# A change to a kernel

A Trainium2 kernel in raw Bass for eight cores. Each change is traced through the code before it is run; then its result is given, and at the end why.

## The inputs

From the reference program:

~~~python
D_MODEL = 1024
BATCH = 8
SEQ = 4096
DEPTH = 2
DEC_BATCH = 8
DEC_SEQ = 2048
PAST_LEN = 128
N_MEM = 256
D_FF = 4 * D_MODEL
CROSS_HEADS = 4
CROSS_HEAD_DIM = D_MODEL // CROSS_HEADS
S5_WIDTH = D_MODEL // 2
S5_GROUP = 16
S5_GROUPS = S5_WIDTH // S5_GROUP
S5_STATE = 64
SGU_WIDTH = D_MODEL // 2
SGU_HEADS = 4
SGU_HEAD_DIM = SGU_WIDTH // SGU_HEADS
SGU_CHUNK = 128
AB_IN = S5_WIDTH + 2 * SGU_WIDTH
AB_OUT = S5_WIDTH + SGU_WIDTH
POOL_WINDOWS = (2, 4, 8, 16)
POOL_GROUPS = len(POOL_WINDOWS)
POOL_GROUP_DIM = D_MODEL // POOL_GROUPS
N_EVEN = (DEPTH + 1) // 2
N_ODD = DEPTH // 2
EPS = 1e-6
kernel_name = "hybrid_s5_sgu_pool_macaron_encoder"
def setup_inputs(seed: int = 0) -> dict:
    key = jax.random.key(seed)
    keys = iter(jax.random.split(key, 48))
    f32 = jnp.float32
    def nrm(shape, scale):
        return jax.random.normal(next(keys), shape, f32) * scale
    def gain(shape):
        return 1.0 + 0.01 * jax.random.normal(next(keys), shape, f32)
    D, F, G, P, C = D_MODEL, D_FF, S5_GROUPS, S5_STATE, S5_GROUP
    inp = {}
    inp['x_prompt'] = nrm((BATCH, SEQ, D), 1.0)
    inp['x_sample'] = nrm((DEC_BATCH, DEC_SEQ, D), 1.0)
    inp['mem_prompt'] = nrm((BATCH, N_MEM, D), 1.0)
    inp['mem_sample'] = nrm((DEC_BATCH, N_MEM, D), 1.0)
    inp['ffn1_norm'] = gain((DEPTH, D))
    inp['ffn1_w_gate'] = nrm((DEPTH, D, F), D ** -0.5)
    inp['ffn1_w_up'] = nrm((DEPTH, D, F), D ** -0.5)
    inp['ffn1_w_down'] = nrm((DEPTH, F, D), F ** -0.5)
    inp['mix_norm'] = gain((DEPTH, D))
    inp['ab_w_in'] = nrm((N_EVEN, D, AB_IN), D ** -0.5)
    inp['s5_lambda_re'] = -0.5 + 0.01 * jax.random.normal(next(keys), (N_EVEN, 2, G, P), f32)
    inp['s5_lambda_im'] = (np.pi * jnp.arange(P, dtype=f32)
                           + 0.01 * jax.random.normal(next(keys), (N_EVEN, 2, G, P), f32))
    inp['s5_log_dt'] = jax.random.uniform(next(keys), (N_EVEN, 2, G), f32,
                                          minval=math.log(1e-3), maxval=math.log(1e-1))
    inp['s5_b_re'] = nrm((N_EVEN, 2, G, P, C), (2 * C) ** -0.5)
    inp['s5_b_im'] = nrm((N_EVEN, 2, G, P, C), (2 * C) ** -0.5)
    inp['s5_c_re'] = nrm((N_EVEN, 2, G, C, P), P ** -0.5)
    inp['s5_c_im'] = nrm((N_EVEN, 2, G, C, P), P ** -0.5)
    inp['s5_d'] = nrm((N_EVEN, S5_WIDTH), 1.0)
    inp['s5_w_glu'] = nrm((N_EVEN, S5_WIDTH, S5_WIDTH), S5_WIDTH ** -0.5)
    inp['sgu_norm_g'] = gain((N_EVEN, SGU_WIDTH))
    inp['sgu_norm_b'] = nrm((N_EVEN, SGU_WIDTH), 0.01)
    inp['sgu_w_s'] = nrm((N_EVEN, SGU_HEADS, SGU_CHUNK, SGU_CHUNK), SGU_CHUNK ** -0.5)
    inp['sgu_b_s'] = gain((N_EVEN, SGU_HEADS, SGU_CHUNK))
    inp['ab_w_out'] = nrm((N_EVEN, AB_OUT, D), AB_OUT ** -0.5)
    inp['pool_w'] = nrm((N_ODD, POOL_GROUPS, POOL_GROUP_DIM, POOL_GROUP_DIM), POOL_GROUP_DIM ** -0.5)
    inp['pool_scale'] = gain((N_ODD, D))
    inp['cross_norm'] = gain((DEPTH, D))
    inp['mem_norm'] = gain((DEPTH, D))
    inp['cross_w_q'] = nrm((DEPTH, D, D), D ** -0.5)
    inp['cross_w_kv'] = nrm((DEPTH, D, 2 * D), D ** -0.5)
    inp['cross_w_o'] = nrm((DEPTH, D, D), D ** -0.5)
    inp['ffn2_norm'] = gain((DEPTH, D))
    inp['ffn2_w_gate'] = nrm((DEPTH, D, F), D ** -0.5)
    inp['ffn2_w_up'] = nrm((DEPTH, D, F), D ** -0.5)
    inp['ffn2_w_down'] = nrm((DEPTH, F, D), F ** -0.5)
    inp['final_norm'] = gain((D,))
    return inp
~~~

## The kernel

This version passes the check below. Parts that the changes do not touch are left out, as marked.

~~~python
import math
import numpy as np
import concourse.bass as bass
import concourse.mybir as mybir
from concourse.bass_utils import run_bass_kernel_spmd
F32 = mybir.dt.float32
BF16 = mybir.dt.bfloat16
I32 = mybir.dt.int32
ALU = mybir.AluOpType
AF = mybir.ActivationFunctionType
AX = mybir.AxisListType
D = 1024
DT = 8
# ... lines 14 to 17 left out
NMEM = 256
NT = 1024
HALO = 8
XW = NT + 2 * HALO
EPS = 1e-6
RING = 16
HOLD = 8
XB = DT * XW * 4
HB = DT * NT * 2
# ... lines 27 to 29 left out
OFF_ACT = OFF_H1 + HB
NACT = 16
OFF_TMP = OFF_ACT + NACT * NT * 2
# ... lines 33 to 36 left out
TB = 16
S5C = dict(LR=0, LI=32, LDT=64, BR=96, BI=608, CR=1120, CI=1632, DL=2144, N=2176)
class Buf:
    __slots__ = ("w", "r")
    def __init__(self):
        self.w = None
        self.r = {}
# ... lines 44 to 56 left out
class KB:
    NS = 64
    def __init__(self, nc, sems):
# ... lines 60 to 63 left out
        for nm in ("pe", "act", "dve", "pool", "sp"):
# ... lines 65 to 67 left out
        self.gen = [self.new_dsem() for _ in range(16)]
# ... lines 69 to 80 left out
    def _waits(self, eng, reads, writes, extra=()):
        need = {}
        def add(tok):
# ... lines 84 to 114 left out
    def op(self, en, reads, writes, meth, **kw):
        if not self.live:
            return
        eng = self.E[en]
        self._waits(eng, reads, writes)
        eng.n += 1
        eng.prog.append(("i", meth, kw, eng.si, eng.n))
        self._commit(eng, (eng.si, eng.n), reads, writes)
    def group(self, en, reads, writes, calls):
        if not self.live:
            return
        eng = self.E[en]
        self._waits(eng, reads, writes)
        for (m, kw) in calls[:-1]:
            eng.prog.append(("i", m, kw, None, 0))
        eng.n += 1
        eng.prog.append(("i", calls[-1][0], calls[-1][1], eng.si, eng.n))
        self._commit(eng, (eng.si, eng.n), reads, writes)
    def dma(self, reads, writes, out, in_, dsem=None, q="sp", **kw):
        if not self.live:
            return
        eng = self.E[q]
        if dsem is None:
            dsem = self.gen[self.geni % len(self.gen)]
            self.geni += 1
        extra = [(dsem.si, dsem.count)] if dsem.count else []
        self._waits(eng, reads, writes, extra)
        dsem.count += 16
        eng.prog.append(("i", "dma_start", dict(out=out, in_=in_, **kw), dsem.si, dsem.count))
        self._commit(eng, (dsem.si, dsem.count), reads, writes)
# ... lines 145 to 156 left out
    def emit(self):
# ... lines 158 to 160 left out
        for eng in self.E.values():
            for it in eng.prog:
                if it[0] == "w":
                    waited.add((it[1], it[2]))
# ... lines 165 to 173 left out
        sl = self.semlist
        def replay(h, prog, attach=True):
            pend = []
            for it in prog:
# ... lines 178 to 189 left out
                ins = getattr(h, it[1])(**it[2])
                if pend:
                    ins._wait_ge(pend[-1][0], pend[-1][1])
                pend = []
                if it[3] is not None:
                    if it[3] in comp_si:
                        if (it[3], it[4]) in remap:
                            ins.then_inc(sl[it[3]], 1)
                    else:
                        ins.then_inc(sl[it[3]], 16)
# ... lines 200 to 222 left out
def pack_weights(inp):
    parts, table, base = [], {}, 0
    def add(name, arr):
# ... lines 226 to 248 left out
    for nm in VEC_NAMES:
# ... lines 250 to 277 left out
class Norm:
    def __init__(self, vname, xk, c, hk, on_done=None, gate=None, lag=16):
        self.vname, self.xk, self.c, self.hk = vname, xk, c, hk
        self.n = 0
        self.on_done, self.gate, self.lag = on_done, gate, lag
        self.on_part = None
class Prog:
    def __init__(self, NU, table):
        self.NU, self.table = NU, table
    def reset(self):
# ... lines 288 to 292 left out
        self.mmc = 0
        self.dq = []
        self.hver = {}
        self.sgi = self.sqi = self.rsi = self.pbi = 0
        self.bg_on = False
        self.dyb_b, self.xs_b = {}, {}
        self.smat_b = [Buf() for _ in range(16)]
# ... lines 300 to 305 stand in the diff
        self.xr_b = [Buf(), Buf()]
        self.xt_b = [Buf(), Buf()]
        self.wbf_b = [Buf() for _ in range(self.NU)]
        self.lnst_b = [Buf(), Buf()]
        self.kv_b = [Buf(), Buf()]
        self.ring_b = [Buf() for _ in range(RING)]
        self.psum_b = [Buf() for _ in range(8)]
        self.x_b = [[[Buf() for _ in range(2)] for _ in range(DT)] for _ in range(2)]
        self.xh_b = [Buf(), Buf()]
        self.h_b = [[[Buf() for _ in range(2)] for _ in range(DT)] for _ in range(2)]
        self.act_b = [[Buf() for _ in range(2)] for _ in range(NACT)]
        self.sq_b = [Buf() for _ in range(4)]
        self.rs_b = [Buf() for _ in range(3)]
        self.acc_b = [Buf(), Buf()]
        self.aopen = [None, None]
        self.sg_b = [Buf() for _ in range(4)]
        self.tb = [Buf() for _ in range(18)]
        self.yb_b = [[Buf() for _ in range(2)] for _ in range(4)]
        self.vln_b = [Buf() for _ in range(4)]
        self.c_b = Buf()
    def direct(self, upto):
        kb = self.kb
        while self.wissued < upto:
            k = self.wissued
            v, b = self.dst[k % len(self.dst)]
# ... lines 331 to 338 left out
    def direct_load(self):
        while self.dld < min(self.ndir, self.wissued + len(self.dst)):
# ... lines 341 to 343 left out
    def direct_store(self, k):
        self.kb.dma([self.ring_b[k % RING]], [self.wbf_b[k]], out=self.wbf[:, k * 1024:(k + 1) * 1024],
                    in_=self.ring[:, k % RING, :])
    def wnext(self, name, idx):
# ... lines 348 to 350 left out
        if self.dry:
# ... lines 352 to 354 left out
        kb = self.kb
# ... lines 356 to 358 left out
        while self.wissued < limit:
# ... lines 360 to 366 left out
            s0 = j0 % RING
            p0 = pos[sched[j0]]
            self.bg_need(p0 + n)
            kb.dma([self.wbf_b[p0 + k] for k in range(n)], [self.ring_b[s0 + k] for k in range(n)],
                   out=self.ring[:, s0:s0 + n, :],
                   in_=self.wbf[:, p0 * 1024:(p0 + n) * 1024].rearrange("p (u n) -> p u n", u=n),
                   dsem=self.ring_d[s0])
            self.wissued = j1
        assert self.wissued > i
        return i
    def av(self, dt, off_bytes, dims):
# ... lines 378 to 383 stand in the diff
        assert self.dry or i < self.wissued <= i + RING, (i, self.wissued)
        return self.ring[:, i % RING, lo:lo + n]
    def rb(self, i):
        return self.ring_b[i % RING]
    def ps(self):
        i = self.psi % self.nbank
        self.psi += 1
        return self.psum[:, i, :], self.psum_b[i]
    def build(self):
        import contextlib
        nc = bass.Bass("TRN2", target_bir_lowering=False)
# ... lines 395 to 403 left out
        self.Dz = [nc.dram_tensor(f"Dz{q}", [4, 128, TB, n // TB], BF16) for q, n in enumerate((LP, LS))]
        self.Dg = [nc.dram_tensor(f"Dg{q}", [4, TB, 128, n // TB], BF16) for q, n in enumerate((LP, LS))]
# ... lines 406 to 411 left out
        with contextlib.ExitStack() as st:
            def sb(name, shape, dt):
                return st.enter_context(nc.sbuf_tensor(name, shape, dt))
            self.ar_bf = sb("arena", [128, ARENA // 2], BF16)
            self.ar_f32 = self.ar_bf.bitcast(F32)
            self.X = [self.av(F32, o, [[XW, DT], [1, XW]]) for o in (OFF_X0, OFF_X1)]
            self.H = [self.av(BF16, o, [[NT, DT], [1, NT]]) for o in (OFF_H0, OFF_H1)]
            self.act = self.av(BF16, OFF_ACT, [[NT, NACT], [1, NT]])
            self.ring = self.av(BF16, OFF_RING, [[1024, RING], [1, 1024]])
            self.sq = sb("sq", [128, 4, 512], BF16)
            self.rs = sb("rs", [128, 3, 512], F32)
            self.acc = sb("acc", [128, 2, 512], F32)
            self.sg = sb("sg", [128, 4, 512], BF16)
            self.vecs = sb("vecs_sb", [128, len(VEC_NAMES) * 8], F32)
            self.ones = sb("ones", [128, 128], BF16)
            self.epsc = sb("epsc", [128, 1], F32)
# ... lines 428 to 437 stand in the diff
            self.wst = self.av(BF16, OFF_TMP + 16384, [[1, 512]])
            self.bsr = self.av(BF16, OFF_TMP + 17408, [[1, 512]])
            self.ybt = self.av(BF16, OFF_TMP, [[NT, 4], [1, NT]])
            self.vlnt = self.av(BF16, OFF_TMP + 8192, [[512, 4], [1, 512]])
            self.psum = st.enter_context(nc.psum_tensor("psum", [128, 8, 512], F32))
            sems = [st.enter_context(nc.semaphore(f"s{i}")) for i in range(64)]
            self.kb = KB(nc, sems)
            self.ring_d = [self.kb.new_dsem() for _ in range(RING)]
            self.sched = []
            self.dry = True
            self.reset()
            self.body()
            self.order = list(dict.fromkeys(self.sched))
# ... lines 451 to 453 left out
            self.dry = False
# ... lines 455 to 463 left out
    def xc(self, xk, d, c):
        return self.X[xk][:, d, HALO + 512 * c:HALO + 512 * c + 512]
    def hc(self, hk, d, c):
        return self.H[hk][:, d, 512 * c:512 * c + 512]
    def inherit(self, bufs, olds):
        for o in olds:
            toks = list(o.r.items()) + ([o.w] if o.w is not None else [])
            for b in bufs:
                for (si, v) in toks:
                    if b.r.get(si, 0) < v:
                        b.r[si] = v
# ... lines 475 to 480 left out
    def delay(self, n, fn):
        self.dq.append((self.mmc + n, fn))
# ... lines 483 to 510 left out
    def norm_add(self, nm, d):
        si = self.sqi % 4
        self.sqi += 1
        xb, xv = self.x_b[nm.xk][d][nm.c], self.xc(nm.xk, d, nm.c)
        a, ab = self.acc[:, nm.c, :], self.acc_b[nm.c]
        if nm.n == 0:
            assert self.aopen[nm.c] is None, (nm.vname, nm.c)
            self.aopen[nm.c] = nm
            self.kb.op("act", [xb], [ab], "activation", out=a, in_=xv, func=AF.Square)
        else:
            assert self.aopen[nm.c] is nm
            si = self.sqi % 4
            self.sqi += 1
            sv, sb = self.sq[:, si, :], self.sq_b[si]
            self.kb.op("act", [xb], [sb], "activation", out=sv, in_=xv, func=AF.Square)
            last = nm.n == DT - 1
            self.kb.op("pool", [ab, sb], [sb if last else ab], "tensor_tensor", out=sv if last else a, in0=a, in1=sv,
                       op=ALU.add)
        nm.n += 1
        if nm.n == DT:
            self.aopen[nm.c] = None
            self.delay(nm.lag, lambda: self.norm_mm(nm, si))
    def norm_mm(self, nm, si):
        pt, b = self.ps()
        self.kb.group("pe", [self.sq_b[si], self.c_b], [b],
                      [("matmul", dict(out=pt, lhsT=self.ones[:], rhs=self.sq[:, si, :], start=True, stop=True))])
        ri = self.rs_finish(pt, b, 512)
        self.delay(6, lambda: self.norm_apply(nm, ri))
    def rs_finish(self, pt, b, n):
        kb = self.kb
        ri = self.rsi
        self.rsi += 1
        kb.op("act", [b, self.c_b], [self.rs_b[ri % 3]], "activation", out=self.rs[:, ri % 3, 0:n], in_=pt[:, 0:n],
              func=AF.Ln, bias=self.epsc[:], scale=1.0 / D)
        kb.op("act", [self.rs_b[ri % 3]], [self.rs_b[ri % 3]], "activation", out=self.rs[:, ri % 3, 0:n],
              in_=self.rs[:, ri % 3, 0:n], func=AF.Exp, scale=-0.5)
        return ri
    def norm_apply(self, nm, ri, d0=0):
        if nm.gate is not None and not nm.gate():
            self.delay(8, lambda: self.norm_apply(nm, ri))
            return
        kb = self.kb
        assert self.rsi - ri <= 3, (nm.vname, ri, self.rsi)
        for d in range(d0, d0 + 2):
            xb = self.x_b[nm.xk][d][nm.c]
            if nm.hk is None:
                dst, dst_b = self.xc(nm.xk, d, nm.c), xb
            else:
                dst, dst_b = self.hc(nm.hk, d, nm.c), self.h_b[nm.hk][d][nm.c]
            kb.op("dve", [xb, self.c_b, self.rs_b[ri % 3]], [dst_b], "scalar_tensor_tensor",
                  out=dst, in0=self.xc(nm.xk, d, nm.c), scalar=self.vcol(nm.vname, d), in1=self.rs[:, ri % 3, :],
                  op0=ALU.mult, op1=ALU.mult)
        if nm.on_part is not None:
            nm.on_part(nm.c, d0)
        if d0 + 2 < DT:
            self.delay(8, lambda: self.norm_apply(nm, ri, d0 + 2))
            return
        if nm.hk is not None:
            self.hver[(nm.hk, nm.c)] = nm.vname
        if nm.on_done is not None:
            nm.on_done()
    def norms(self, vname, xk, hk, on_done=None, gate=None, lag=16):
        return [Norm(vname, xk, c, hk, None if on_done is None else (lambda c=c: on_done(c)), gate, lag)
                for c in range(2)]
    def x_add(self, pt, pb, xk, d, c, nm=None, scalar=None):
# ... lines 576 to 585 left out
        kb = self.kb
# ... lines 587 to 603 left out
    def ffn(self, which, layer, xk, hk, nm=None, on_x=None, bg=None, drain=True):
# ... lines 605 to 611 left out
        for hf in range(2):
            fs = list(range(16 * hf, 16 * hf + 16))
            if hf == 0:
                sl = [(self.wnext(f"{which}_gate{layer}", f), self.wnext(f"{which}_up{layer}", f)) for f in fs[:4]]
# ... lines 616 to 628 left out
            for d in range(DT):
                if hf == 1 and d >= 4:
                    continue
                sl = [self.wnext(f"{which}_down{layer}", d * 4 + 2 * hf + q) for q in range(2)]
# ... lines 633 to 643 left out
    def kv_gen(self, layer, seq, x1=False):
        kb = self.kb
# ... lines 646 to 654 left out
        kb.dma([], mfb, out=mfv, in_=srcv[:, :, seq * NMEM:(seq + 1) * NMEM])
        for _ in range(4):
            yield
        pt, pb = self.ps()
# ... lines 659 to 671 left out
        ri = self.rs_finish(pt, pb, NMEM)
# ... lines 673 to 687 left out
        for nb in range(2):
            sl = [self.wnext(f"wv{layer}", nb * 4 + q) for q in range(4)]
# ... lines 690 to 698 left out
        kb = self.kb
# ... lines 700 to 702 left out
        for mt in range(2):
# ... lines 704 to 710 left out
    def att_pv(self, hd, c, P, Pb):
        kb = self.kb
        pt, pb = self.ps()
        self.pe(pb, [([Pb[mt]], dict(out=pt, lhsT=self.ones[:], rhs=P[:, mt, :], start=(mt == 0), stop=(mt == 1)))
                     for mt in range(2)], [self.c_b])
        ri = self.rsi % 3
# ... lines 717 to 727 left out
    def cross(self, layer, xk, hk, nm, bg=None):
        kb = self.kb
# ... lines 730 to 742 left out
        sl = [self.wnext(f"wq{layer}", dt) for dt in range(DT)]
# ... lines 744 to 753 left out
        sl = [self.wnext(f"wo{layer}", dt) for dt in range(DT)]
# ... lines 755 to 764 left out
    def body(self):
        kb = self.kb
        kb.dma([], [self.c_b], out=self.vecs[:], in_=self.vecs_d.ap())
# ... lines 768 to 772 left out
        for c in range(2):
            for d in range(0, DT, 4):
                self.load_c(self.xT, [], 0, tiles[0][1], c, d0=d, dn=4)
            if c == 0 and not self.dry:
                self.dst = [(self.av(F32, OFF_TMP + 4096 * k, [[1, 1024]]), Buf()) for k in range(3)]
                self.dst += [(v, Buf()) for v in self.kv32]
# ... lines 779 to 783 left out
    def load_c(self, src, src_b, xk, t0, c, q="sp", d0=0, dn=DT):
        srcv = src.ap().rearrange("(dt p) t -> p dt t", p=128)
        self.kb.dma(src_b, [self.x_b[xk][d][c] for d in range(d0, d0 + dn)],
                    out=self.X[xk][:, d0:d0 + dn, HALO + 512 * c:HALO + 512 * c + 512],
                    in_=srcv[:, d0:d0 + dn, t0 + 512 * c:t0 + 512 * c + 512], q=q)
    def store_c(self, dst, xk, t0, c, q="sp"):
        dstv = dst.ap().rearrange("(dt p) t -> p dt t", p=128)
        b = Buf()
        self.kb.dma([self.x_b[xk][d][c] for d in range(DT)], [b],
                    out=dstv[:, :, t0 + 512 * c:t0 + 512 * c + 512],
                    in_=self.X[xk][:, :, HALO + 512 * c:HALO + 512 * c + 512], q=q)
# ... lines 795 to 797 left out
    def norm0(self, c):
        kb = self.kb
        nm = Norm("ffn1_norm0", 0, c, 0)
        pt, pb = self.ps()
        for d in range(DT):
            si = self.sqi % 4
            self.sqi += 1
            sv, sb = self.sq[:, si, :], self.sq_b[si]
            kb.op("act", [self.x_b[0][d][c]], [sb], "activation", out=sv, in_=self.xc(0, d, c), func=AF.Square)
            kb.group("pe", [sb, self.c_b], [pb],
# ... lines 808 to 813 stand in the diff
        gen = self.setup_gen()
        self.xnow = [None, None]
        for ti, (sq_, t0, s0, sl) in enumerate(tiles):
            last = ti + 1 == len(tiles)
            nxt = tiles[(ti + 1) % len(tiles)][1]
            if ti == 1:
                self.bg_mode(2)
                self.bg_on = True
                self.bg_every = 1
            elif ti == 2:
                self.bg_mode(1)
                gen = self.s5_gen(1)
            elif ti == 3:
                self.bg_every = 2
            def normed(c, nxt=nxt, last=last):
                def ld():
# ... lines 830 to 853 stand in the diff
        kb = self.kb
        def step():
            if nn is not None:
                next(nn, None)
        sv = [self.wnext("win_v", q) for q in range(4)]
        sz = [self.wnext("win_a", mt) for mt in range(4)]
        if not self.dry:
            assert self.wissued >= self.ndir
            self.inherit([b for r in self.yb_b for b in r] + self.vln_b + self.tb, [b for _, b in self.dst])
        stb = self.lnst_b
        for c in range(2):
            self.need_h(hk, c, "mix_norm0")
            for j8 in range(4 * c, 4 * c + 4):
                pt, pb = self.ps()
                o = 128 * j8
                self.pe(pb, [([self.h_b[hk][kt][c]],
                              dict(out=pt, lhsT=self.H[hk][:, kt, o:o + 128],
                                   rhs=self.wr(sv[kt // 2], (kt % 2) * 512, 512),
                                   start=(kt == 0), stop=(kt == DT - 1))) for kt in range(DT)],
                        [self.rb(s) for s in sv])
                vg, vgb = self.arow_f32(j8)
                st = self.lnst[:, j8, :]
                kb.op("act", [pb], vgb, "activation", out=vg, in_=pt, func=AF.Gelu_apprx_tanh)
                kb.op("dve", vgb, [stb[c]], "bn_stats", out=st[:, 0:6], in_=vg)
                kb.op("dve", [stb[c]], [stb[c]], "bn_aggr", out=st[:, 6:8], in_=st[:, 0:6])
                if c == 1:
                    step()
# ... lines 881 to 895 stand in the diff
                        kb.op("dve", vgb + [stb[c]], vgb, "tensor_scalar", out=vg, in0=vg, scalar1=st[:, 6:7],
                              scalar2=st[:, 8:9], op0=ALU.subtract, op1=ALU.mult)
                        if c == 0:
                            self.vgain(j8)
        j0 = (t0 - s0) // TB
# ... lines 901 to 907 stand in the diff
        yb_done = Buf()
        self.dyb_b[t0] = yb_done
        for c in range(2):
            for mt in range(4):
                pt, pb = self.ps()
                self.pe(pb, self.mm_h(hk, c, su[mt], pt), [self.rb(su[mt])])
                kb.op("act", [pb], [self.act_b[12 + mt][c]], "activation", out=self.arow(12 + mt, c * 512, 512),
                      in_=pt, func=AF.Gelu_apprx_tanh)
                if not last:
                    step()
            for j8 in range(4 * c, 4 * c + 4):
                pt2, pb2 = self.ps()
                vln = self.vlnt[:, j8 % 4, :]
                items = [([], dict(out=pt2, lhsT=self.bl[0:8, 0:128], rhs=self.bsr[0:8, :], start=True, stop=False))]
                for hd in range(4):
                    cs = slice(hd * 128, hd * 128 + 128)
                    items.append(([self.vln_b[j8 % 4]], dict(out=pt2[:, cs], lhsT=vln[:, cs], rhs=self.wst[:, cs],
                                                             start=False, stop=hd == 3)))
                self.pe(pb2, items, [self.c_b])
                if c == 0:
                    self.vgain(j8 + 4)
                ybo = self.av(BF16, OFF_TMP + 256 * j8, [[NT, 4], [1, 128]])
                ubi = self.av(BF16, OFF_ACT + (12 * NT + 128 * j8) * 2, [[NT, 4], [1, 128]])
                kb.op("dve", [pb2] + [self.act_b[12 + r][c] for r in range(4)], [self.yb_b[r][c] for r in range(4)],
                      "tensor_tensor", out=ybo, in0=pt2.rearrange("p (a b) -> p a b", a=4), in1=ubi, op=ALU.mult)
                if not last:
                    step()
        kb.dma([self.yb_b[r][c] for r in range(4) for c in range(2)], [yb_done],
               out=self.Dyb.ap().rearrange("ct p t -> p ct t")[:, :, t0:t0 + NT], in_=self.ybt)
        while nn is not None and next(nn, 0) is None:
            pass
    def vgain(self, j8):
        vg, vgb = self.arow_f32(j8)
        self.kb.op("pool", vgb + [self.c_b], [self.vln_b[j8 % 4]], "tensor_tensor", out=self.vlnt[:, j8 % 4, :],
                   in0=vg, in1=self.gbt, op=ALU.mult)
    def load_mixin(self, sq_, t0, s0, q="sp"):
        kb = self.kb
        j0 = (t0 - s0) // TB
        for ct in range(4):
# ... lines 947 to 949 left out
        kb.dma([self.dyb_b[t0]], [b for r in range(4, 8) for b in self.h_b[0][r]], out=self.H[0][:, 4:8, :],
               in_=self.Dyb.ap().rearrange("ct p t -> p ct t")[:, :, t0:t0 + NT])
        self.hver[(0, 0)] = self.hver[(0, 1)] = ("mixin", t0)
    def mix_c(self, t0, xk, nm, bg=None):
        kb = self.kb
        assert self.hver[(0, 0)] == ("mixin", t0)
        sl = [self.wnext("wglu", u) for u in range(2)]
        for c in range(2):
            for mt in range(4):
                pt, pb = self.ps()
                s = sl[mt // 2]
                self.pe(pb, [([self.h_b[0][kt][c]],
                              dict(out=pt.rearrange("p (t j) -> p t j", t=TB), lhsT=self.wt(s, (mt % 2) * 4 + kt),
                                   rhs=self.av(BF16, OFF_H0 + (kt * NT + 32 * c) * 2, [[64, TB], [1, 32]]),
# ... lines 964 to 967 left out
                kb.op("dve", [self.h_b[0][mt][c], self.sg_b[si]], [self.act_b[mt][c]], "tensor_tensor",
                      out=self.arow(mt, c * 512, 512).rearrange("p (j t) -> p j t", t=TB),
                      in0=self.av(BF16, OFF_H0 + (mt * NT + 15 * 64 + 32 * c) * 2, [[1, 32], [-64, TB]]),
                      in1=bass.AP(self.sg, si * 512 + 15 * 32, [[2048, 128], [1, 32], [-32, TB]]), op=ALU.mult)
                if bg is not None:
                    next(bg, None)
        sl = [self.wnext("wout", dt) for dt in range(DT)]
        for c in range(2):
            for dt in range(DT):
                pt, pb = self.ps()
                items = []
                for n, kt in enumerate((4, 5, 6, 7, 0, 1, 2, 3)):
                    rb = self.h_b[0][kt][c] if kt >= 4 else self.act_b[kt][c]
                    rhs = self.hc(0, kt, c) if kt >= 4 else self.arow(kt, c * 512, 512)
                    items.append(([rb], dict(out=pt, lhsT=self.wt(sl[dt], kt), rhs=rhs, start=(n == 0), stop=(n == 7))))
                self.pe(pb, items, [self.rb(sl[dt])])
                self.x_add(pt, pb, xk, dt, c, nm)
    def phase_c(self, tiles):
        kb = self.kb
        gen = self.s5_gen(0)
        for ti, (sq_, t0, s0, sl) in enumerate(tiles):
            nt = tiles[ti + 1] if ti + 1 < len(tiles) else None
            nx = None if nt is None else nt[1]
            self.mix_c(t0, 0, self.norms("cross_norm0", 0, 1), gen)
            self.cross(0, 0, 1, self.norms("ffn2_norm0", 0, 0), gen)
            sw = nt is not None and nt[0] != sq_
# ... lines 994 to 999 stand in the diff
                self.bg_every = 6
            if nx is not None:
                self.load_mixin(*nt[:3])
            def on_x(d, c, t0=t0, nx=nx):
                self.delay(8, lambda: self.swap_out(d, c, t0, nx))
            bg, dr = gen, False
            if nt is None:
                self.bg_flush()
                self.inherit([b for r in self.x_b[1] for b in r] + [self.xh_b[1]], self.x1_b)
                bg, dr = self.e_next(tiles, 0, True), True
            elif sw:
# ... lines 1011 to 1013 left out
    def swap_out(self, d, c, t0, nx):
        kb = self.kb
        cs = slice(512 * c, 512 * c + 512)
        b = Buf()
        kb.dma([self.x_b[0][d][c]], [b], out=self.xs[d * 128:(d + 1) * 128, t0 + 512 * c:t0 + 512 * c + 512],
               in_=self.xc(0, d, c))
        self.xs_b[(t0, c, d)] = b
        if nx is not None:
            self.delay(24, lambda: kb.dma([self.xs_b[(nx, c)]], [self.x_b[0][d][c]], out=self.xc(0, d, c),
                                          in_=self.xs[d * 128:(d + 1) * 128, nx + 512 * c:nx + 512 * c + 512]))
    def load_halo(self, xk, t0, seq0, seqlen):
        kb = self.kb
        X = self.X[xk]
        lo = max(t0 - HALO, seq0)
        hi = min(t0 + NT + HALO, seq0 + seqlen)
        srcv = self.xs.ap().rearrange("(dt p) t -> p dt t", p=128)
        allx = [b for r in self.x_b[xk] for b in r] + [self.xh_b[xk]]
        if lo > t0 - HALO:
            kb.op("pool", [], allx, "memset", ap=X[:, :, 0:HALO], constant=0.0)
        if hi < t0 + NT + HALO:
            kb.op("pool", [], allx, "memset", ap=X[:, :, HALO + NT:XW], constant=0.0)
        src_b = [self.xs_b[(t, c, d)] for t in (t0 - NT, t0, t0 + NT) for c in range(2) for d in range(DT)
                 if (t, c, d) in self.xs_b and seq0 <= t < seq0 + seqlen]
        kb.dma(src_b, allx, out=X[:, :, HALO + (lo - t0):HALO + (hi - t0)], in_=srcv[:, :, lo:hi])
        return lo > t0 - HALO, hi < t0 + NT + HALO
    def e_load(self, tiles, i):
        if i < len(tiles):
            sq_, t0, s0, sl = tiles[i]
            self.e_edge[i] = self.load_halo((i + 1) % 2, t0, s0, sl)
    def e_next(self, tiles, i, kv):
        kb = self.kb
        wins = (2, 4, 8, 16)
        xk, hp, hcx = (i + 1) % 2, i % 2, 1 - i % 2
        X = self.X[xk]
# ... lines 1048 to 1060 left out
        for q, (c0, cn) in enumerate(((0, 512), (512, 512), (1024, XW - 1024))):
            a, ab = xn[:, 0:cn], xnb
            for dt in range(DT):
# ... lines 1064 to 1069 left out
                sv, sb = self.sq[:, si, 0:cn], self.sq_b[si]
                kb.op("act", allx, [sb], "activation", out=sv, in_=xv, func=AF.Square)
                last = dt == DT - 1
# ... lines 1073 to 1114 left out
        nm = self.norms("cross_norm1", xk, hcx, gate=lambda: self.gu_done)
        sl = [self.wnext("wpool", u) for u in range(2)]
        for c in range(2):
            for do in range(DT):
                gi, mt = do // 2, do % 2
# ... lines 1120 to 1129 left out
        kb = self.kb
        self.e_load(tiles, 1)
        for i, (sq_, t0, s0, sl) in enumerate(tiles):
# ... lines 1133 to 1153 left out
    def small_setup(self):
        kb = self.kb
        tmp = self.av(F32, OFF_H1, [[1, 2048]])
        tb = Buf()
        kb.dma([], [tb], out=tmp, in_=self.sgup_d.ap())
# ... lines 1159 to 1167 left out
        kb.dma([], [tb2], out=l8[4:8, :], in_=bass.AP(self.sgup_d, 1024, [[128, 4], [1, 128]]))
        kb.dma([], [tb2], out=r8[0:4, :], in_=self.sgup_d[0:4, 1536:2048])
        for _ in range(5):
            yield
        kb.op("dve", [tb], [self.c_b], "tensor_copy", out=self.wst, in_=tmp[:, 0:512])
        kb.op("dve", [tb], [self.c_b], "tensor_copy", out=self.gbt, in_=tmp[:, 512:1024])
        kb.op("dve", [tb2], [self.c_b], "tensor_copy", out=self.bl[0:8, 0:128], in_=l8[0:8, :])
        yield
        yield
        pt, pb = self.ps()
        kb.group("pe", [tb2, self.c_b], [pb], [("matmul", dict(out=pt[0:8, :], lhsT=e8, rhs=self.wst, start=True, stop=True))])
        kb.op("dve", [tb2, pb], [tb2], "tensor_tensor", out=r8[0:8, :], in0=pt[0:8, :], in1=r8[0:8, :], op=ALU.add)
# ... lines 1180 to 1182 left out
        kb.op("dve", [tb2], [self.c_b], "tensor_tensor", out=self.bsr[0:8, :].rearrange("p (a b) -> p a b", a=4), in0=ra[0:8],
              in1=rb[0:8], op=ALU.add)
        self.inherit([b for r in self.h_b[1] for b in r], [tb2])
        self.inherit([b for r in self.h_b[1] for b in r], [tb])
    def bg_init(self):
        self.bg_k = self.bgi = self.bgo = 0
        self.bgp = self.bg_done = 0 if self.dry else self.ndir
        self.bg_ld, self.bg_ct = [], []
        self.bg_every = 2
        self.bg_cfg = None
    def bg_mode(self, m):
        self.bg_idle()
        if m is None:
            self.bg_cfg = None
            return
# ... lines 1198 to 1204 stand in the diff
            o, ni, n = ((0, 3, 2), (20480, 2, 1))[m]
            ins = [(self.av(F32, OFF_X1 + o + k * n * 4096, [[1, n * 1024]]), Buf()) for k in range(ni)]
            o += ni * n * 4096
            self.inherit(self.kv_b, self.kv_own)
        outs = [(self.av(BF16, OFF_X1 + o + k * n * 2048, [[1, n * 1024]]), Buf()) for k in range(2)]
        new = [b for _, b in ins + outs]
        self.inherit(new, self.x1_b)
        self.x1_b = self.x1_b + new
        self.bg_cfg = (ins, outs, n)
        self.bgi = self.bgo = 0
    def bg_one(self, load=True):
        if self.dry:
            return
        kb = self.kb
        ins, outs, n = self.bg_cfg
        ld, ct = self.bg_ld, self.bg_ct
        nc_, ns_ = len(ld), len(ct)
        if load and self.bgp < self.NU:
            v, b = ins[self.bgi % len(ins)]
# ... lines 1224 to 1226 left out
            kb.dma([], [b], out=v[:, 0:k * 1024], in_=self.wall[:, p * 1024:(p + k) * 1024])
            ld.append((v, b, p, k))
        if nc_:
# ... lines 1230 to 1232 left out
            kb.op("act", [b], [wb], "copy", out=w[:, 0:k * 1024], in_=v[:, 0:k * 1024])
            ct.append((w, wb, p, k))
        if ns_:
            w, wb, p, k = ct.pop(0)
            kb.dma([wb], [self.wbf_b[p + q] for q in range(k)], out=self.wbf[:, p * 1024:(p + k) * 1024],
# ... lines 1238 to 1246 left out
    def bg_idle(self):
        while self.bg_ld or self.bg_ct:
            self.bg_one(False)
# ... lines 1250 to 1252 left out
    def setup_gen(self):
        kb = self.kb
        C = S5C
        off = [OFF_X1]
# ... lines 1257 to 1270 left out
        kb.dma([], [b_p5], out=f(o_p5, [[1, C["N"]]]), in_=self.s5p_d.ap())
        for _ in self.small_setup():
# ... lines 1273 to 1370 left out
        off[0] = o_scr
# ... lines 1372 to 1378 left out
        def dve_set(gp, d, nm):
# ... lines 1380 to 1385 left out
            if nm == "Q":
                xr, xi = [f(o_p5 + 4 * (C[q] + dg * 16), [[0, n], [1, 16]]) for q in ("CR", "CI")]
                xb, ob = [b_p5], b_Q[d]
                outr, outi = f(o_Q[d][0], dX), f(o_Q[d][1], dX)
            else:
                xr, xi = [f(q + 4 * dg * 16, [[0, n], [1, 16]]) for q in (o_bbr, o_bbi)]
# ... lines 1392 to 1458 left out
    def s5_gen(self, sq_):
        kb = self.kb
        J = (LP, LS)[sq_] // TB
# ... lines 1462 to 1493 left out
        def load_o(gp):
# ... lines 1495 to 1497 left out
            for gpar in range(2):
                for ks in range(2):
                    src = bass.AP(self.Kd, (2 * gp + gpar) * 16 * 496 + 8 * ks * 16, [[16, 8], [496, 16], [1, 256]])
                    c0 = 1024 + (gpar * 2 + ks) * 256
                    kb.dma([self.kd_b[gp]], [mb[k][1 + gpar * 2 + ks]], out=MA[k][:, c0:c0 + 256], in_=src)
            return k
        for h in range(2):
            kn = load_a(8 * h)
            us = [load_u(8 * h + i) for i in range(NU_ - 1)]
            yield
            for i in range(8):
# ... lines 1509 to 1513 left out
                if sq_:
                    yield
                m, ku = MA[k], us[i]
                for d in range(2):
                    pt, pb = self.ps()
                    calls = []
                    for gpar in range(2):
                        for ri in range(2):
                            for ks in range(2):
                                c0 = (((d * 2 + ks) * 2 + ri) * 2 + gpar) * 64
                                calls.append(("matmul", dict(out=pt[gpar * 64:gpar * 64 + 64, ri * J:(ri + 1) * J],
                                                             lhsT=m[:, c0:c0 + 64], rhs=U[ku][:, ks, gpar, :],
                                                             start=(ks == 0), stop=(ks == 1))))
                    kb.group("pe", ub[ku] + [mb[k][0]], [pb], calls)
                    kb.op("act", [pb], [shb, shh], "copy", out=SH[:, d, :, i, :],
                          in_=pt[:, 0:2 * J].rearrange("p (r j) -> p r j", r=2))
                yield
            A1, A2 = [bass.AP(self.lam16, w * 32 + 8 * h, [[128, 128], [64, 2], [16, 2], [1, 8]]) for w in range(2)]
            v3 = [[16, 2], [8, 2], [1, 8]]
            T1, T2 = [bass.AP(self.xt, 32 * w, [[64, 128]] + v3) for w in range(2)]
            for k in range(J):
# ... lines 1535 to 1543 stand in the diff
                else:
                    kb.op("pool", [xpb, self.c_b], [self.xt_b[0]], "tensor_tensor", out=T1, in0=A1, in1=Xp, op=ALU.mult)
                    kb.op("pool", [xpb, self.c_b], [self.xt_b[1]], "tensor_tensor", out=T2, in0=A2, in1=Xs, op=ALU.mult)
                    kb.op("pool", self.xt_b, [self.xt_b[0]], "tensor_tensor", out=T1, in0=T1, in1=T2, op=ALU.add)
                    kb.op("pool", [self.xt_b[0], shb], [xb], "tensor_tensor", out=X, in0=T1, in1=Sj, op=ALU.add)
                if k % 4 == 3:
                    j0, s0 = k - 3, 32 * (sl - 3)
                    for d in range(2):
# ... lines 1552 to 1558 stand in the diff
            us = [load_u(8 * h + i) for i in range(NU_ - 1)]
            yield
            for i in range(8):
                gp = 8 * h + i
                k = kn
                if i < 7:
                    kn = load_o(gp + 1)
                if i + NU_ - 1 < 8:
                    us.append(load_u(gp + NU_ - 1))
                if sq_:
                    yield
                m, gk, ku = MA[k], i % 2, us[i]
                for gpar in range(2):
                    g = 2 * gp + gpar
                    ps_ = slice(gpar * 64, gpar * 64 + 64)
                    pt, pb = self.ps()
                    calls = []
                    for mt in range(2):
                        def mm(a, b, lhsT, rhs, st, sp, mt=mt):
                            calls.append(("matmul", dict(out=pt[:, mt * J + a:mt * J + b], lhsT=lhsT, rhs=rhs, start=st, stop=sp)))
                        for ks in range(2):
                            c0 = 1024 + (gpar * 2 + ks) * 256 + mt * 128
                            mm(0, J, m[:, c0:c0 + 128], U[ku][:, ks, gpar, :], ks == 0, False)
                        for d in range(2):
                            for ri in range(2):
                                c0 = (d * 2 + ri) * 256 + mt * 128
                                a, b, e = (1, J, 0) if d == 0 else (0, J - 1, 1)
                                mm(a, b, m[ps_, c0:c0 + 128], SH[ps_, d, ri, i, e:e + J - 1], False, d == 1 and ri == 1)
                    kb.group("pe", ub[ku] + mb[k] + [shb, shh], [pb], calls)
                    kb.op("act", [pb], [gb[gk][gpar]], "activation", out=G[gk][:, gpar, :, :],
                          in_=pt[:, 0:2 * J].rearrange("p (m j) -> p m j", m=2), func=AF.Gelu_apprx_tanh)
                    for mt in range(2):
                        dst = bass.AP(self.Dg[sq_], ((g // 8 * TB + 8 * mt) * 128 + g % 8 * 16) * J,
# ... lines 1592 to 1604 left out
        for nm, n in ((f"wq{i}", 8), (f"wk{i}", 8), (f"wv{i}", 8), (f"wo{i}", 8)):
            table[nm] = base
            base += n
    for nm, n in (("win_a", 8), ("win_v", 4), ("wglu", 2), ("wout", 8), ("wpool", 2)):
# ... lines 1609 to 1627 left out
def kernel(**inp):
# ... lines 1629 to 1631 left out
    in_maps, _, _ = make_inputs(inp, order)
# ... lines 1633 to 1636 left out
~~~

## The check

Each version is built for the chip and then run in the instruction-level simulator with its race detector on. The run must end, and the outputs must be finite and agree with the reference within bounds. A version can fail by a data race, a semaphore race, a deadlock, NaN or inf, wrong values, a read of memory that it has not written, or a refusal by the build. The simulator fills memory that was never written with NaN and refuses most reads of bytes that still belong to an earlier tile.

## Change 1, to the kernel above

~~~diff
--- before.py
+++ after.py
@@ -300,6 +300,7 @@
         self.kd_b = [Buf() for _ in range(16)]
         self.sq_b5 = [Buf() for _ in range(16)]
         self.kv_own = []
+        self.sqx_b = [Buf() for _ in range(DT)]
         self.dz_b = [[], []]
         self.dg_b = [[Buf() for _ in range(64)] for _ in range(2)]
         self.x1_b = []
@@ -378,6 +379,8 @@
         if dt == F32:
             return bass.AP(self.ar_f32, off_bytes // 4, [[ARENA // 4, 128]] + dims)
         return bass.AP(self.ar_bf, off_bytes // 2, [[ARENA // 2, 128]] + dims)
+    def xrv(self, off, dims):
+        return self.av(F32, OFF_TMP + 15360 + 4 * off, dims)
     def wt(self, i, k):
         return self.wr(i, k * 128, 128)
     def wr(self, i, lo, n):
@@ -428,10 +431,10 @@
             self.kvm = sb("kvm", [128, 4096], BF16)
             self.ktb = bass.AP(self.kvm, 0, [[4096, 128], [NMEM, DT], [1, NMEM]])
             self.vvb = bass.AP(self.kvm, 2048, [[4096, 128], [D, 2], [1, D]])
+            self.sqx = bass.AP(self.kvm, 0, [[4096, 128], [512, DT], [1, 512]])
             self.kv32 = [bass.AP(self.kvm.bitcast(F32), 1024 * k, [[2048, 128], [1, 1024]]) for k in range(2)]
             self.lam16 = sb("lam16", [128, 2, 2, 32], F32)
             self.lnst = sb("lnst", [128, 8, 12], F32)
-            self.xr = sb("xr", [128, 8, 32], F32)
             self.xt = sb("xt", [128, 2, 32], F32)
             self.gbt = self.av(F32, OFF_TMP + 12288, [[1, 512]])
             self.bl = self.av(BF16, OFF_TMP + 14336, [[1, 512]])
@@ -808,6 +811,7 @@
                      [("matmul", dict(out=pt, lhsT=self.ones[:], rhs=sv, start=(d == 0), stop=(d == DT - 1)))])
         self.norm_apply(nm, self.rs_finish(pt, pb, 512))
     def phase_a(self, tiles):
+        kb = self.kb
         self.norm0(0)
         self.flush()
         self.delay(24, lambda: self.norm0(1))
@@ -830,24 +834,40 @@
                     self.load_c(self.xs if last else self.xT, [self.xs_b[(nxt, c)]] if last else [], 0, nxt, c, "act")
                     self.xnow[c] = nxt
                 self.delay(24, ld)
-            nm = self.norms("mix_norm0", 0, 1, normed, lag=22)
+            nm = self.norms("mix_norm0", 0, 1, normed)
             def on_x(d, c, t0=t0):
                 if d == DT - 1:
                     self.delay(24, lambda: self.store_a(t0, c))
             self.ffn("ffn1", 0, 0, 0, nm, on_x, gen, last or ti == 1)
+            if ti == 0 and not self.dry:
+                self.inherit(self.sqx_b, [b for _, b in self.dst[3:]])
+            elif ti == 1:
+                self.bg_idle()
+                self.inherit(self.sqx_b, self.kv_own)
             if last:
                 self.bg_on = False
                 self.bg_mode(None)
+                self.inherit(self.kv_b, self.kv_own + self.sqx_b)
                 self.load_mixin(*tiles[0][:3], q="act")
                 nn = self.kv_gen(0, tiles[0][0], True)
             else:
                 def gen_n(nxt=nxt):
-                    for nm in self.norms("ffn1_norm0", 0, 0, lag=28):
+                    for nm in self.norms("ffn1_norm0", 0, 0):
                         while self.xnow[nm.c] != nxt:
                             yield
                         for d in range(DT):
-                            self.norm_add(nm, d)
-                            yield
+                            kb.op("act", [self.x_b[0][d][nm.c]], [self.sqx_b[d]], "activation", out=self.sqx[:, d, :],
+                                  in_=self.xc(0, d, nm.c), func=AF.Square)
+                            if d % 2:
+                                yield
+                        yield
+                        pt, pb = self.ps()
+                        kb.group("pe", self.sqx_b + [self.c_b], [pb],
+                                 [("matmul", dict(out=pt, lhsT=self.ones[:], rhs=self.sqx[:, d, :], start=(d == 0),
+                                                  stop=(d == DT - 1))) for d in range(DT)])
+                        ri = self.rs_finish(pt, pb, 512)
+                        self.delay(6, lambda nm=nm, ri=ri: self.norm_apply(nm, ri))
+                        yield
                 nn = gen_n()
             self.mix_a(sq_, t0, s0, 1, nn, last)
     def mix_a(self, sq_, t0, s0, hk, nn, last):
@@ -881,15 +901,14 @@
             for mt in range(4):
                 pt, pb = self.ps()
                 self.pe(pb, self.mm_h(hk, c, sz[mt], pt), [self.rb(sz[mt])])
-                zo = self.av(BF16, OFF_ACT + ((8 + mt) * NT + 32 * c) * 2, [[1, 32], [64, TB]])
-                kb.op("act", [pb], [self.act_b[8 + mt][c]], "copy", out=zo, in_=pt.rearrange("p (j s) -> p j s", s=TB))
+                zo = self.av(BF16, OFF_ACT + ((8 + mt) * NT + 32 * c) * 2, [[64, TB], [1, 32]])
+                kb.op("act", [pb], [self.act_b[8 + mt][c]], "copy", out=zo, in_=pt.rearrange("p (j s) -> p s j", s=TB))
                 if c == 1:
                     step()
                 if mt == 1:
                     r = slice(4 * c, 4 * c + 4)
-                    kb.op("act", [stb[c], self.c_b], [stb[c]], "activation", out=self.lnst[:, r, 8],
-                          in_=self.lnst[:, r, 7], func=AF.Sqrt, bias=self.epsc[:], scale=1.0)
-                    kb.op("dve", [stb[c]], [stb[c]], "reciprocal", out=self.lnst[:, r, 8], in_=self.lnst[:, r, 8])
+                    kb.op("pool", [stb[c]], [stb[c]], "tensor_scalar", out=self.lnst[:, r, 8], in0=self.lnst[:, r, 7],
+                          scalar1=EPS, scalar2=-0.5, op0=ALU.add, op1=ALU.pow)
                     for j8 in range(4 * c, 4 * c + 4):
                         vg, vgb = self.arow_f32(j8)
                         st = self.lnst[:, j8, :]
@@ -901,7 +920,7 @@
         for ct in range(4):
             zb = Buf()
             self.dz_b[sq_].append(zb)
-            self.delay(4 + 36 * ct, lambda ct=ct, zb=zb: kb.dma(
+            self.delay(4 + 30 * ct if last else 108 + 36 * ct, lambda ct=ct, zb=zb: kb.dma(
                 self.act_b[8 + ct], [zb], out=self.Dz[sq_][ct][:, :, j0:j0 + 64],
                 in_=self.av(BF16, OFF_ACT + (8 + ct) * NT * 2, [[64, TB], [1, 64]])))
         su = [self.wnext("win_a", 4 + mt) for mt in range(4)]
@@ -994,6 +1013,7 @@
             self.ffn("ffn2", 0, 0, 0, self.norms("ffn1_norm1", 0, 1), None, gen, sw)
             if sw:
                 gen = None
+                self.inherit(self.tb, self.xr_b)
                 self.inherit(self.tb, self.u3_b)
                 self.bg_mode(0)
                 self.bg_on = True
@@ -1198,7 +1218,7 @@
         if m == 2:
             ins = [(v, Buf()) for v in self.kv32]
             if not self.dry:
-                self.inherit([b for _, b in ins], [b for _, b in self.dst[3:]])
+                self.inherit([b for _, b in ins], [b for _, b in self.dst[3:]] + self.sqx_b)
             self.kv_own = [b for _, b in ins]
             o, n = 29184, 1
         else:
@@ -1535,9 +1555,9 @@
                 jf, jb = k, J - 1 - k
                 Sj = self.av(BF16, OFF_X1 + 2 * jf, [[16 * J + jb - jf, 2], [8 * J, 2], [J, 8]])
                 sl, pl = k % 8, (k - 1) % 8
-                X = bass.AP(self.xr, 32 * sl, [[256, 128]] + v3)
-                Xp = bass.AP(self.xr, 32 * pl, [[256, 128]] + v3)
-                Xs = bass.AP(self.xr, 32 * pl + 8, [[256, 128], [16, 2], [-8, 2], [1, 8]])
+                X = self.xrv(32 * sl, v3)
+                Xp = self.xrv(32 * pl, v3)
+                Xs = self.xrv(32 * pl + 8, [[16, 2], [-8, 2], [1, 8]])
                 xb, xpb = self.xr_b[sl // 4], self.xr_b[pl // 4]
                 if k == 0:
                     kb.op("pool", [shb], [xb], "tensor_copy", out=X, in_=Sj)
@@ -1552,7 +1572,7 @@
                         ja, sp = (j0, 1) if d == 0 else (J - 1 - j0, -1)
                         kb.op("act", [xb], [shh], "copy",
                               out=self.av(BF16, OFF_X1 + 2 * (d * 16 * J + ja), [[8 * J, 2], [J, 8], [sp, 4]]),
-                              in_=bass.AP(self.xr, s0 + 16 * d, [[256, 128], [8, 2], [1, 8], [32, 4]]))
+                              in_=self.xrv(s0 + 16 * d, [[8, 2], [1, 8], [32, 4]]))
                 if k % 2 == 1:
                     yield
             kn = load_o(8 * h)
~~~

### Trace

1. Hunks in order.
 - `reset`: adds `sqx_b`, eight `Buf`s.
 - `xrv`: an F32 view at `OFF_TMP + 15360`.
 - Tensors: adds `sqx`, 8 x 512 bf16 over `kvm`; drops the tensor `xr`.
 - `phase_a`: adds `kb`; `mix_norm0` uses the default lag 16; three `inherit` calls and one `bg_idle` are added; `gen_n` squares all eight tiles into `sqx` and sums them on PE.
 - `mix_a`: `zo` takes another loop order; Act Sqrt and DVE reciprocal become one Pool `tensor_scalar` with add and pow.
 - Dz stores: new delays.
 - `phase_c`: `tb` inherits `xr_b`.
 - `bg_mode(2)`: inherits `sqx_b` too.
 - `s5_gen`: `X`, `Xp`, `Xs` and the copy into SH use `xrv`.

2. Bytes of `xrv`. The old `xr` is 8*32*4 = 1024 bytes, so the new one spans TMP bytes 15360 to 16384. `ybt` takes 0 to 8192, `vlnt` 8192 to 12288, `gbt` 12288 to 14336, `bl` 14336 to 15360, `wst` starts at 16384 and `bsr` at 17408. The three TMP entries of `dst` end at 12288. None of these overlaps.

3. Indices of `xrv`. Slot 7 starts at element 224. `X` reaches 224 + 16 + 8 + 7 = 255. `Xs` starts at 32*pl + 8 and steps -8, so it stays in its slot. The SH copy for k = 3 has s0 = 0, for k = 7 s0 = 128, and with d = 1 ends at 128 + 16 + 8 + 7 + 96 = 255. Multiplying `off` by 4 makes it an element offset as before. At k = 0 `tensor_copy` writes the whole slot before k = 1 reads it.

4. Does another user of TMP hit bytes 15360 to 16384 while a scan is live? `s5_gen(1)` runs in phase A, where the tenants in step 2 live. `s5_gen(0)` runs in phase C beside `cross`. After the sequence switch, `self.inherit(self.tb, self.xr_b)` hands its tokens to `tb`, after the draining `ffn`. Which `tb` entries `cross` uses before the switch is in left-out lines. The printed lines show no collision.

5. `sqx` against `kv32` and `kvm`. `kvm` has 4096 bf16; `sqx` fills 8*512 = 4096, exactly. It overlaps both `kv32` tiles, `ktb` and `vvb`, so hand-overs matter.
 - Tile 0: `self.inherit(self.sqx_b, [b for _, b in self.dst[3:]])` runs after the ffn, but `mix_a` then calls `wnext` for `sv` and `sz`, and only afterwards asserts `self.wissued >= self.ndir`. Can a conversion reading `dst[3:]` be added after the inherit? `ndir` and the limit are left out, so possibly. The first `sqx` write comes in `step()` at c == 1, after Act has waited on PE matmuls that read h of c = 1. Those h tiles are written by DVE `norm_apply`, delayed past the last `x_add` by 16 + 6 and more. If Act or DVE converts, the h chain probably covers the reads, subject to where the delayed applies land. The converter is not printed. No failure is shown.
 - Tile 1 start: `bg_mode(2)` gives the new `ins` the tokens of `dst[3:] + self.sqx_b`. The loop draining `nn` at the end of `mix_a` has already issued all `sqx` reads.
 - Tile 1 after the ffn: `bg_idle()` empties `bg_ld` and `bg_ct`, then `sqx_b` inherits `kv_own`.

6. Could background conversion load `kv32` again in tile 1's `mix_a`, since `bg_on` stays True? `kv_own` would not know the `sqx` accesses. Printed callers in phase A are `bg_idle` and, through `wnext`, `bg_need`; the paced caller is left out. `bg_done` starts at `ndir`, and the assertion shows that at least the weights issued by then are direct. Whether the paced caller also runs in `mix_a` stays unseen; a risk, not a finding.

7. Later tiles. `bg_mode(1)` at tile 2 does not use `kv32`. Before `kv_gen` in the last tile, `self.inherit(self.kv_b, self.kv_own + self.sqx_b)` carries the PE reads of `sqx`. Closed. In the dry pass `bg_ld` is empty and `dst` is guarded.

8. `gen_n` by hand. For c = 0: d = 0, 1, yield; d = 2, 3, yield; to d = 7, four yields, one more, then the PE group. Each Act write is tracked on `sqx_b[d]`; the group lists all eight plus `c_b`. For c = 1 the writes wait for PE's reads. The group has start at d = 0 and stop at d = 7 in one bank, with no other instruction between. `rs_finish` reads the bank. The lambda binds `nm` and `ri` by default arguments. The rs ring has 3 entries and the apply chain lasts 6 + 3*8 = 30 counts; with two norms, no three later `rs_finish` calls fit behind one. The `acc` and `aopen` state is no longer touched here, so `mix_norm0` can use it freely.

9. `zo`. Old: out address 1*j + 64*s from in element j*16 + s. New: out 64*s + 1*j from in viewed `p s j`. Same pairs, same 512 elements. Closed.

10. Reciprocal square root. `lnst[:, r, 7]` is the variance from `bn_aggr`. (var + EPS)^(-0.5) equals the old value. At mt == 1 all four j8 of this c are done; `stb[c]` makes Pool wait for DVE, and DVE's `tensor_scalar` waits for Pool. SBUF only, so Pool may touch it. The Trainium skill does not say whether Pool takes a pow; it leaves a small risk of refusal. The operand is 4 elements per partition and positive, so no NaN arises.

11. Dz delays. The remainder of `mix_a` has 8 groups of 8 matmuls and 8 groups of 5, so 104 matmuls if `mmc` counts matmuls. For a tile that is not last the stores become due at 108, 144, 180, 216, thus 4, 40, 76 and 112 matmuls into the next ffn. Does that ffn overwrite rows 8 to 11 first? Row f follows f pairs over two halves, 32 matmuls each, so row 8 comes no earlier than about 256. Safe. For the last tile: 4, 34, 64, 94, all within `mix_a`.

12. Does `s5_gen(1)` read Dz before a store is queued? Its first `next` falls in the ffn of tile 2. A `Buf` in `dz_b` without a token gives no wait. Early `load_u` calls need channels of gp 0 and 1, thus ct 0, due at 108, inside the first ffn group. gp 4 (ct 1) is loaded after at least two iterations, each with an extra yield under `if sq_`. With one step per group or slower, ct 1 at 40 matmuls is five groups in, before the sixth `next`. gp 8 and 12 come much later. It holds unless ffn steps `bg` before its first group; those lines are left out. This is the tightest margin in the change.

13. Weighing. No printed line yields a certain fault. The remaining risks, in order of meeting, are the `dst[3:]` hand-over of tile 0, a paced background load over `sqx` in tile 1, the late Dz stores before `s5_gen(1)`, and `tb` use beside `xrv`. The riskiest new access is the Act write of `sqx` over `kv32`; `self.bg_idle()` with the inherit from `kv_own` closes it as far as printed. The forecast is that the version passes.

Verdict before the run: it passes the check (chance of passing: 71 in 100).

### Result

The version was refused by the build.

~~~text
AssertionError: tensor_scalar on nc.gpsimd: op0=add and op1=pow must each be one of bypass, add, subtract, mult, max, min, is_equal, is_gt, is_ge, is_le, is_lt, the Pool engine's TENSOR_SCALAR op set (neuron-cc: NCC_IXCG966 "Instruction engine check failed (Pool)"; a bit-vector op pair is a Vector-engine-only form there, NCC_IBIR766). not_equal and the bit-vector ops run on nc.vector.tensor_scalar; divide, pow, mod and abs_max on neither engine's tensor_scalar
  line 462, in build: self.kb.emit()
  line 204, in emit: getattr(block, hmap[nm])(lambda h, p=eng.prog: replay(h, p))
  line 204, in <lambda>: getattr(block, hmap[nm])(lambda h, p=eng.prog: replay(h, p))
  line 190, in replay: ins = getattr(h, it[1])(**it[2])
~~~

## Trying a fix

Step 10 raised it: the Pool `tensor_scalar` writing `lnst[:, r, 8]` carries op0=add and op1=pow, which the build refuses at replay. The message bars pow from the Vector form too, so moving engines fails. Act Ln then Exp with scale -0.5, as in `rs_finish`, keeps Sqrt and reciprocal out.

~~~diff
--- before.py
+++ after.py
@@ -908,6 +908,8 @@
                 if mt == 1:
                     r = slice(4 * c, 4 * c + 4)
-                    kb.op("pool", [stb[c]], [stb[c]], "tensor_scalar", out=self.lnst[:, r, 8], in0=self.lnst[:, r, 7],
-                          scalar1=EPS, scalar2=-0.5, op0=ALU.add, op1=ALU.pow)
+                    kb.op("act", [stb[c], self.c_b], [stb[c]], "activation", out=self.lnst[:, r, 8],
+                          in_=self.lnst[:, r, 7], func=AF.Ln, bias=self.epsc[:], scale=1.0)
+                    kb.op("act", [stb[c]], [stb[c]], "activation", out=self.lnst[:, r, 8],
+                          in_=self.lnst[:, r, 8], func=AF.Exp, scale=-0.5)
                     for j8 in range(4 * c, 4 * c + 4):
                         vg, vgb = self.arow_f32(j8)
~~~

Exp(-0.5 * Ln(var + EPS)) is the wanted reciprocal square root, and `rs_finish` already passes with the same two functions, `epsc` and in-place form. `stb[c]` orders Act after `bn_aggr` and DVE after Exp. The build stopped in `emit`, so the assertions made while the program is recorded had held. What remains is what the refusal hid: the hand-overs of `sqx` and `xrv` and the late Dz stores, which weigh more than the patch. Chance of passing: 77 in 100.

The patched version failed with a data race.

~~~text
RaceCondition: Single-core race (core 0)
WRITE(kvm) without proper synchronization with prior op READ(kvm) which is Pool instruction #134, but this WRITE is only synchronized with Pool instructions through #133.
Prior Instruction I-60263 :  PL TensorCopy wait:S[s58]>=256 out=[dt.bfloat16@arena_set+66816:[[91648, 128], [1, 1024]]] in=[dt.float32@kvm_set+1024:[[2048, 128], [1, 1024]]]  update:S[s60]++1
Current Instruction I-47174 : ACT Activation out=[dt.bfloat16@kvm_set+2048:[[4096, 128], [1, 512]]] in=[dt.float32@arena_set+4168:[[45824, 128], [1, 512]], 0, 1, 0] func=ActivationFunctionType.Square 
  Fil
~~~

### A second try, on top of the first

The refusal is gone and a fault it hid now shows. Pool instruction #134, a TensorCopy, reads kvm from F32 element 1024: that is `kv32[1]`, the entry `dst[4]`. The Act Square writes kvm from bf16 element 2048, `sqx` d = 4, the same byte 4096; its input, element 4168 = 4*1040 + 8, is c = 0. Act waits only through #133. `phase_a` copies the tokens of `dst[3:]` before `mix_a`, whose `wnext` calls for `sv` and `sz` likely still add direct conversions. Step 5 left this open. The tokens have to be taken after the assertion `self.wissued >= self.ndir`, where `tb` takes them, and before the first `step()`. Step 6 names the same slip in tile 1: a paced load into `kv32` after `bg_idle()` likely goes untracked, so `bg_on` pauses until `bg_mode(1)`.

~~~diff
--- before.py
+++ after.py
@@ -827,4 +827,5 @@
             elif ti == 2:
                 self.bg_mode(1)
+                self.bg_on = True
                 gen = self.s5_gen(1)
             elif ti == 3:
@@ -840,7 +841,6 @@
                     self.delay(24, lambda: self.store_a(t0, c))
             self.ffn("ffn1", 0, 0, 0, nm, on_x, gen, last or ti == 1)
-            if ti == 0 and not self.dry:
-                self.inherit(self.sqx_b, [b for _, b in self.dst[3:]])
-            elif ti == 1:
+            if ti == 1:
+                self.bg_on = False
                 self.bg_idle()
                 self.inherit(self.sqx_b, self.kv_own)
@@ -880,5 +880,5 @@
         if not self.dry:
             assert self.wissued >= self.ndir
-            self.inherit([b for r in self.yb_b for b in r] + self.vln_b + self.tb, [b for _, b in self.dst])
+            self.inherit([b for r in self.yb_b for b in r] + self.vln_b + self.tb + self.sqx_b, [b for _, b in self.dst])
         stb = self.lnst_b
         for c in range(2):
~~~

After the assertion no direct conversion remains, so `sqx_b` holds the last reads of both `kv32` tiles before Act writes; on later tiles those tokens are old and harmless. The pause closes the tile 1 opening if the paced caller runs there. It may leave fewer weights converted when `bg_mode(None)` comes, but four more tiles follow. The late Dz stores and the `xrv` hand-overs, hidden until now, remain the main risk. Chance of passing: 71 in 100.

The patched version passed the check.

The run confirms both edits together, not on a chip. Ln and Exp cure the refusal; the later inherit cures the race. No run tested the pause of `bg_on` alone: it guesses at the left-out paced caller, may be more order than needed, and gives up any background conversion during tile 1's `mix_a`. Reading element 4168 as c = 0 takes `OFF_X0` as 0, which is not printed. The printed lines show no further place to mend.

## Why change 1 failed

The rule for the first fault comes from the message: the Pool `tensor_scalar` admits a fixed op set, and pow is on neither engine's `tensor_scalar`. `kb.op` only records the call, so the test comes when `emit` replays it. Before the change, Act Sqrt and DVE reciprocal did this work in allowed forms. Ln followed by Exp computes the same value with allowed functions, so it cures the refusal.

The second fault rests on `inherit`: it copies the tokens that the old `Buf`s hold at that moment. A read recorded on them afterwards adds nothing to `sqx_b`, and Act and Pool are ordered only by such tokens. The race shows a conversion read that escaped the copy. Before the change no printed line of tile 0's `mix_a` wrote `kvm`; `bg_mode(2)` took the tokens of `dst[3:]` at tile 1, after the conversions, and `tb` took them behind the assertion.

On a chip. The build refuses this version, so no program exists and nothing reaches a chip.

The trace in hindsight. Step 10 went wrong. It checked value, buffers and memory, then left "a small risk of refusal" and went on; step 13 left that risk out of its ranking. The printed code gave a warning: `ALU.pow` was an op that no other printed line uses, while every other printed Pool arithmetic call uses only `ALU.mult` or `ALU.add`.

Step 5 saw that a conversion could follow the inherit, yet ended with "No failure is shown". It weighed Act and DVE as the converter; the run shows a Pool `TensorCopy`. The inherit stood before the `wnext` calls and the assertion stood after them, which was reason enough to count the place as open. Step 13 named this hand-over first among its risks, but then gave the riskiest write as closed by `bg_idle()` and `kv_own`, which concern tile 1 and not tile 0.

The patched version pauses the paced load of step 6 without a run that shows it failing. Step 6 misreads the assertion, though: `self.wissued >= self.ndir` shows that all direct weights have been issued by then, not that every weight issued by then is direct.

Step 11 says "Row f follows f pairs over two halves, 32 matmuls each, so row 8 comes no earlier than about 256". A gate and up pair over both column halves is 4 groups of 8 matmuls, 32 in all, so 8 rows give 256; the number holds if both halves are done per row, which the printed lines do not show.

To carry over. When a change moves arithmetic to Pool `tensor_scalar`, check each of `op0` and `op1` against the engine's allowed ops as well as its memory and dtype. `pow` is refused there, and on the Vector engine's `tensor_scalar` too. When tokens are copied from one buffer's record to another's, place the copy after the last access on the old record that the new accesses must wait for, and before the first of those new accesses.
